# A change to a kernel

A Trainium2 kernel in raw Bass. Each change is traced through the code before it is run; then its result is given, and at the end why.

## The inputs

From the reference program:

~~~python
D_MODEL = 1024
BATCH = 1
SEQ = 512
DEPTH = 2
DEC_BATCH = 1
DEC_SEQ = 32
PAST_LEN = 128
CHUNK = 64
N_PAIRS = DEPTH // 2
EPS = 1e-6
NEG_INF = -1e30
ROPE_THETA = 500000.0
HEAD_DIM = 64
ROT_DIM = HEAD_DIM // 4
Q_BLOCK = 128
POOL_WINDOWS = (2, 4, 8, 16)
POOL_GROUP = D_MODEL // 8
D_A = len(POOL_WINDOWS) * POOL_GROUP
POOL_STATE = max(POOL_WINDOWS) - 1
H_B = D_MODEL // 128
HKV_B = 2
GQA_B = H_B // HKV_B
WINDOW = 128
WIN_CHUNKS = WINDOW // CHUNK
D_B = H_B * HEAD_DIM
D_EVEN_IN = D_A + D_B + 2 * HKV_B * HEAD_DIM
H_C = 4
DK_C = 64
DV_C = 128
GATE_RANK = 16
GATE_NORM = 16.0
D_CQK = H_C * DK_C
D_C = H_C * DV_C
H_D = 4
HD_D = 64
D_D = H_D * 2 * HD_D
D_ODD_IN = 2 * D_CQK + 2 * D_C + GATE_RANK + 3 * D_D
D_FF = 2816
CONV_W = 3
kernel_name = 'hybrid_streaming_encoder_step'
_drawn_inputs = setup_inputs
def setup_inputs(seed: int = 0) -> dict:
    key = jax.random.key(seed)
    ks = iter(list(jax.random.split(key, 32)))
    def nrm(shape, scale):
        return scale * jax.random.normal(next(ks), shape, jnp.float32)
    def gain(shape):
        return 1.0 + 0.05 * jax.random.normal(next(ks), shape, jnp.float32)
    swa_rows = min(WINDOW, PAST_LEN)
    return {
        'x_prompt': nrm((BATCH, SEQ, D_MODEL), 1.0),
        'x_sample': nrm((DEC_BATCH, DEC_SEQ, D_MODEL), 1.0),
        'cache_pool': nrm((N_PAIRS, DEC_BATCH, POOL_STATE, D_A), 1.0),
        'cache_swa_k': nrm((N_PAIRS, DEC_BATCH, swa_rows, HKV_B, HEAD_DIM), 1.0),
        'cache_swa_v': nrm((N_PAIRS, DEC_BATCH, swa_rows, HKV_B, HEAD_DIM), 1.0),
        'state_gla': nrm((N_PAIRS, DEC_BATCH, H_C, DK_C, DV_C), 0.5),
        'cache_diff_k': nrm((N_PAIRS, DEC_BATCH, PAST_LEN, H_D, 2, HD_D), 1.0),
        'cache_diff_v': nrm((N_PAIRS, DEC_BATCH, PAST_LEN, H_D, 2 * HD_D), 1.0),
        'cache_ffn_conv': nrm((DEPTH, DEC_BATCH, CONV_W - 1, D_FF), 1.0),
        'norm_mix_w': gain((DEPTH, D_MODEL)),
        'norm_ffn_w': gain((DEPTH, D_MODEL)),
        'final_norm_w': gain((D_MODEL,)),
        'even_w_in': nrm((N_PAIRS, D_MODEL, D_EVEN_IN), D_MODEL ** -0.5),
        'pool_w': nrm((N_PAIRS, len(POOL_WINDOWS), POOL_GROUP, POOL_GROUP), POOL_GROUP ** -0.5),
        'pool_scale': gain((N_PAIRS, D_A)),
        'swa_sinks': nrm((N_PAIRS, H_B), 1.0),
        'even_w_out': nrm((N_PAIRS, D_A + D_B, D_MODEL), (D_A + D_B) ** -0.5),
        'odd_w_in': nrm((N_PAIRS, D_MODEL, D_ODD_IN), D_MODEL ** -0.5),
        'gla_w_gate2': nrm((N_PAIRS, GATE_RANK, D_CQK), GATE_RANK ** -0.5),
        'gla_b_gate': nrm((N_PAIRS, D_CQK), 0.1),
        'gla_norm_w': gain((N_PAIRS, DV_C)),
        'diff_lambda': nrm((N_PAIRS, 4, HD_D), 0.1),
        'diff_norm_w': gain((N_PAIRS, 2 * HD_D)),
        'odd_w_out': nrm((N_PAIRS, D_C + D_D, D_MODEL), (D_C + D_D) ** -0.5),
        'ffn_w_up': nrm((DEPTH, D_MODEL, 2 * D_FF), D_MODEL ** -0.5),
        'ffn_conv_w': nrm((DEPTH, CONV_W, D_FF), 0.5),
        'ffn_conv_b': nrm((DEPTH, D_FF), 0.02),
        'ffn_w_down': nrm((DEPTH, D_FF, D_MODEL), D_FF ** -0.5),
    }
def setup_inputs(seed=0):
    import zlib
    import numpy as np
    out = dict(_drawn_inputs(seed))
    spreads = {}
    factors = {'swa_sinks': 8.0, 'gla_norm_w': 3.62, 'diff_norm_w': 3.914, 'ffn_conv_b': 3.719}
    for name, (base, spread) in spreads.items():
        noise = np.random.default_rng([zlib.crc32(name.encode()), seed]).standard_normal(out[name].shape)
        drawn = base * np.exp(spread * noise) if base else spread * noise
        out[name] = jnp.asarray(drawn.astype(out[name].dtype))
    for name, factor in factors.items():
        out[name] = (out[name] * factor).astype(out[name].dtype)
    return out
~~~

## The kernel

This version passes the check below. Parts that the changes do not touch are left out, as marked.

~~~python
import math
from contextlib import ExitStack
import concourse.bass as bass
import numpy as np
from concourse import mybir
F32 = mybir.dt.float32
F32R = mybir.dt.float32r
BF16 = mybir.dt.bfloat16
ALU = mybir.AluOpType
ACT = mybir.ActivationFunctionType
AX = mybir.AxisListType
P = 128
D, SEQ, SMP, PAST = 1024, 512, 32, 128
T = SEQ + SMP
HALF = T // 2
KC = D // P
FF = 2816
FC = FF // P
CHUNK = 64
EPS = 1e-6
NEG = -1e30
LAMBDA_INIT = 0.8 - 0.6 * math.exp(-0.3 * 1)
POOL_W = (2, 4, 8, 16)
PS = 15
UE = PS + SEQ + PS + SMP
GE = 2 + SEQ + 2 + SMP
CO = SEQ + 2 + SMP
KEYS = SEQ + PAST + SMP
THETA, ROT = 500000.0, 16
EVEN_IN, ODD_IN, OUT, UP, DOWN_PARTS = 10, 25, 8, 2 * FC, 3
DOWN = KC * DOWN_PARTS
S_EVEN_OUT = EVEN_IN
S_UP = [EVEN_IN + OUT, 0]
S_DOWN = [S_UP[0] + UP, 0]
S_ODD_IN = S_DOWN[0] + DOWN
S_ODD_OUT = S_ODD_IN + ODD_IN
S_UP[1] = S_ODD_OUT + OUT
S_DOWN[1] = S_UP[1] + UP
NSLAB = S_DOWN[1] + DOWN
RING, RAW = 4, 2
COLS = {}
# ... lines 42 to 47 left out
NCONST = _at
ODD_CHUNKS = (["cr"] + ["cq"] * 2 + ["ck"] * 2 + ["cv"] * 4 + ["dv"] * 4 + ["cg"] * 4 + ["dk"] * 4 + ["dq"] * 4)
EVEN_CHUNKS = ["u"] * 4 + ["v", "k"] + ["q"] * 4
V_KW0, V_ALL = 9, 11
T_STATES = [2, 4, 6, 8, 9]
X_ODD = 3 * KC
NEVEN, NODD, NOUT = 5, 4, 23
PARTNER = [(k + 8) % 16 if k < 16 else k for k in range(32)]
GLA_SLOT0 = 14
TILES = [(t * P, P if t < 4 else SMP) for t in range(5)]
def build(nc, io):
    ctx = ExitStack()
    with ctx:
        base = 16512
        top = [base]
        def at(name, shape, dt, offset):
            return nc.alloc_sbuf_tensor_at(name, shape, dt, offset=offset)
        def sb(name, shape, dt=F32):
            size = int(np.prod(shape[1:])) * (2 if dt == BF16 else 4)
            size = (size + 31) // 32 * 32
            t = at(name, shape, dt, top[0])
            top[0] += size
            return t
# ... lines 71 to 99 left out
        def const(name, *shape):
            a, b = COLS[name]
            v = consts[:, a:b]
            if len(shape) == 2:
                v = v.rearrange("p (a b) -> p a b", a=shape[0])
            if len(shape) == 3:
                v = v.rearrange("p (a b c) -> p a b c", a=shape[0], b=shape[1])
            return v
# ... lines 108 to 111 left out
        def region(prefix, start, end):
            here = [start]
            def take(name, shape):
                t = at(prefix + name, shape, F32, here[0])
                here[0] += (int(np.prod(shape[1:])) * 4 + 31) // 32 * 32
                assert here[0] <= end, name
                return t
            return take
# ... lines 120 to 161 left out
        psum = ctx.enter_context(nc.psum_tensor("psum", [P, 8, 512], F32))
        def pair(k):
            return psum[:, 2 * k:2 * k + 2, 0:HALF]
        def pieces(k):
            return [(psum[:, 2 * k, 0:HALF], 0, HALF),
                    (psum[:, 2 * k + 1, 0:SEQ - HALF], HALF, SEQ - HALF),
                    (psum[:, 2 * k + 1, SEQ - HALF:HALF], SEQ, SMP)]
        def halves(v):
            return v.rearrange("p (h t) -> p h t", h=2)
        def sem(name):
            return ctx.enter_context(nc.semaphore(name))
# ... lines 173 to 205 left out
        EU = [(b, g) for b in range(5) for g in range(2)]
        OU = [(b, h) for b in range(5) for h in range(4)]
        def even_block(b):
            if b == 4:
                return (SEQ, SMP), (SEQ, PAST + SMP), [("cache", P), (4, SMP)]
            lo = max(b - 1, 0)
            return (b * P, P), (lo * P, (b + 1 - lo) * P), [(t, P) for t in range(lo, b + 1)]
        def odd_block(b):
            if b == 4:
                return (SEQ, SMP), (SEQ, PAST + SMP), [("cache", P), (4, SMP)]
            return (b * P, P), (0, (b + 1) * P), [(t, P) for t in range(b + 1)]
        def s_even(u):
            b = u % 2
            return psum[:, 2 * b:2 * b + 2, :].rearrange("p c (h k) -> p (c h) k", h=2)
        class Order:
            def __init__(self, eng, own):
                self.eng, self.own, self.n = eng, own, {}
                self.last = None
            def __call__(self, ins, sem_=None):
                s = self.own if sem_ is None else sem_
                ins.then_inc(s, 1)
                self.n[s.name] = self.n.get(s.name, 0) + 1
                self.last = (s, self.n[s.name])
                return self.n[s.name]
            def wait(self):
                self.eng.wait_ge(*self.last)
        def settle(eng):
            eng.wait_ge(in_const, 16)
# ... lines 234 to 237 left out
            def load(s, r):
                sp.dma_start(w_raw[:, r], io["weights"][s]).then_inc(in_w[r], 16)
# ... lines 240 to 258 left out
            def split(i, k, first=False):
                s = RING * i + k
                pool.wait_ge(in_w[k % RAW], (RING // RAW) * 16 * i + 16 * (k // RAW + 1))
                if not first:
                    pool.wait_ge(ticks, 1)
                    pool.wait_ge(slab_done, s - RING + 1)
                    pool.tensor_tensor(tick[:, :], tick[:, :], tick[:, :], ALU.mult).then_inc(ticks, 1)
                pool.tensor_scalar(w_hi[:, k], w_raw[:, k % RAW], 1.0, 0.0, ALU.mult, ALU.add).then_inc(w_hi_done, 1)
                pool.wait_ge(w_hi_done, s + 1)
                pool.tensor_tensor(w_lo[:, k], w_raw[:, k % RAW], w_hi[:, k].bitcast(F32),
                                   ALU.subtract).then_inc(w_ready, 1)
# ... lines 270 to 277 left out
        def _(pe):
            def tiles(acc, s, pairs, first, last):
                for n, (kt, xh, xl) in enumerate(pairs):
                    wh = w_hi[:, s % RING, kt * P:(kt + 1) * P]
                    wl = w_lo[:, s % RING, kt * P:(kt + 1) * P]
                    for half in range(2):
                        cols = slice(half * HALF, (half + 1) * HALF)
                        out = psum[:, 2 * acc + half, 0:HALF]
                        pe.matmul(out, wh, xh[:, cols], start=first and n == 0, stop=False)
                        pe.matmul(out, wh, xl[:, cols], start=False, stop=False)
                        ins = pe.matmul(out, wl, xh[:, cols], start=False, stop=last and n == len(pairs) - 1)
                return ins
            def h_tiles(c0, c1):
                return [(c, h_hi[:, c], h_lo[:, c]) for c in range(c0, c1)]
            def total(n, acc):
                pe.wait_ge(sum_add, KC * (n + 1))
                for half in range(2):
                    ins = pe.matmul(psum[:, 2 * acc + half, 0:HALF], ones, sumsq[:, half * HALF:(half + 1) * HALF],
                                    start=True, stop=True)
                ins.then_inc(sum_ready, 1)
            def in_projection(n_norm, s0, ev0, chunks, side):
                for n in range(chunks):
                    pe.wait_ge(w_ready, s0 + n + 1)
                    if n >= 2:
                        pe.wait_ge(evac, ev0 + n - 1)
                    for c in range(KC):
                        if n == 0:
                            pe.wait_ge(h_ready, KC * n_norm + c + 1)
                        ins = tiles(2 + n % 2, s0 + n, h_tiles(c, c + 1), c == 0, c == KC - 1)
                    ins.then_inc(slab_done, 1)
                    side(n)
            def out_chunk(s, m, acc, yh, yl, c0):
                pe.wait_ge(w_ready, s + 1)
                part = [(4 * (m % 2) + c, yh[:, c0 + c], yl[:, c0 + c]) for c in range(4)]
                tiles(acc, s, part, True, True).then_inc(slab_done if m % 2 else mid_done, 1)
            def ffn(layer, n_norm, upd0):
                s0, d0, f0 = S_UP[layer], S_DOWN[layer], FC * layer
                def up(i, k, fresh=False):
                    pe.wait_ge(w_ready, RING * i + (s0 + k + 1))
                    if not fresh:
                        pe.wait_ge(y_f if k % 2 else gate_out, 2 * i + (f0 + k // 2 - 1))
                    tiles(k, s0 + k, h_tiles(0, KC), True, True).then_inc(slab_done, 1)
# ... lines 320 to 373 left out
            def even_scores(u):
                b, g = EU[u]
                (q0, nq), (k0, nk), _ = even_block(b)
                if u < 2:
# ... lines 378 to 382 left out
                S = s_even(u)
# ... lines 384 to 393 left out
            even_scores(1)
            for u, (b, g) in enumerate(EU):
                (q0, nq), _, runs = even_block(b)
                pe.wait_ge(p_norm, u + 1)
# ... lines 398 to 412 left out
                for kb, (t, kn) in enumerate(runs):
                    v = e_vc[0:kn, 64 * g:64 * g + 64] if t == "cache" else e_v[0:kn, t, 64 * g:64 * g + 64]
                    ins = pe.matmul(psum[64 * g:64 * g + 64, 4, 0:4 * nq], v, probsT[u % 2][0:kn, kb, 0:4 * nq],
                                    start=kb == 0, stop=kb == len(runs) - 1)
                ins.then_inc(o_ready, 1)
                if u + 2 < len(EU):
                    even_scores(u + 2)
            pe.wait_ge(y_lo_done, 9)
# ... lines 421 to 427 left out
            def turn(n, src, waits):
                for s, v in waits:
                    pe.wait_ge(s, v)
                for t, (c, w) in enumerate(TILES):
                    ins = pe.transpose(psum[0:w, t // 4, (t % 4) * P:(t % 4 + 1) * P], src[:, c:c + w], ident)
                ins.then_inc(turned, 1)
# ... lines 434 to 514 left out
            def odd_scores(u):
                b, h = OU[u]
                (q0, nq), (k0, nk), _ = odd_block(b)
                if u < 2:
# ... lines 519 to 523 left out
                for c in range(2):
                    rows = slice(64 * c, 64 * c + 64)
                    S = psum[0:nq, 2 * (u % 2) + c, 0:nk]
# ... lines 527 to 533 left out
            odd_scores(1)
            for u, (b, h) in enumerate(OU):
                (q0, nq), _, runs = odd_block(b)
                pe.wait_ge(p_norm, 10 + u + 1)
# ... lines 538 to 551 left out
                for kb, (t, kn) in enumerate(runs):
                    v = d_vc[0:kn, h * P:(h + 1) * P] if t == "cache" else o_dv[0:kn, t, h * P:(h + 1) * P]
                    ins = pe.matmul(psum[:, 4, h * nq:(h + 1) * nq], v, probsT[u % 2][0:kn, 0, kb * nq:(kb + 1) * nq],
                                    start=kb == 0, stop=kb == len(runs) - 1)
                ins.then_inc(o_ready, 1)
                if u + 2 < len(OU):
                    odd_scores(u + 2)
                if h == 3:
# ... lines 560 to 571 left out
        def _(ac):
            o = Order(ac, act)
            loop = [None]
            def square(c, n, i=None):
                if i is not None:
                    settle(ac)
                o(ac.activation(sq[:, c % 2], x[:, c] if i is None else x[:, 4 * i + c], ACT.Square), sq_ready)
            def norm(n, acc):
                ac.wait_ge(sum_ready, n + 1)
                o(ac.activation(halves(rstd), pair(acc), ACT.Sqrt, bias=eps, scale=1.0 / D), rms_ready)
                if n < 4:
                    for c in range(KC):
                        ac.wait_ge(h_f, KC * n + c + 1)
                        o(ac.activation(h_hi[:, c], sq[:, c % 2], ACT.Copy), h_hi_done)
            def group_copy(dst, acc, gap):
                for n, (src, c, w) in enumerate(pieces(acc)):
                    at_ = c + gap + (gap if c >= SEQ else 0)
                    ins = ac.activation(dst[:, at_:at_ + w], src, ACT.Copy)
                return ins
            def dma(dst, src, s):
                ac.dma_start(dst, src).then_inc(s, 16)
# ... lines 593 to 619 left out
            def out_squares(n, upd0):
                for m in range(KC):
                    ac.wait_ge(x_upd, upd0 + m + 1)
                    ac.wait_ge(sum_add, KC * n + m - 1)
                    square(m, n)
            dma(consts[:, :], io["consts"], in_const)
            dma(e_wpool[:, :, :], io["pool_w"], in_even)
            dma(e_vc[:, :], io["swa_v"], in_even)
            dma(e_rope[:, :, :], io["rope"], in_even)
            dma(e_kT[:, SEQ:SEQ + PAST], io["swa_k"], in_even)
            dma(e_u[:, :, PS + SEQ:2 * PS + SEQ], io["pool_past"], in_even)
            ac.wait_ge(in_x, 16)
            for c in range(KC):
                if c >= 2:
                    ac.wait_ge(sum_add, c - 1)
                square(c, 0)
            ac.wait_ge(in_const, 16)
            norm(0, 0)
            for n, kind in enumerate(EVEN_CHUNKS):
                ac.wait_ge(slab_done, n + 1)
                acc = 2 + n % 2
                if kind == "u":
                    group_copy(e_u[:, n], acc, PS).then_inc(evac, 1)
                elif kind == "v":
                    ac.activation(halves(e_vT[:, :]), pair(acc), ACT.Copy).then_inc(evac, 1)
                else:
                    if n >= 7:
                        ac.wait_ge(rope_done, n - 6)
                    ac.activation(halves(ez[:, n % 2]), pair(acc), ACT.Copy).then_inc(evac, 1)
                if n == 5:
                    ac.wait_ge(turned, 1)
                    ac.activation(e_v[:, 0:4], psum[:, 0, :].rearrange("p (t f) -> p t f", t=4), ACT.Copy)
                    ac.activation(e_v[0:SMP, 4], psum[0:SMP, 1, 0:P], ACT.Copy).then_inc(v_out, 1)
                if n >= 6:
                    g = n - 6
                    ac.wait_ge(side_mm, g + 1)
                    ac.activation(halves(y_hi[:, g]), pair((g + 1) % 2), ACT.Copy,
                                  scale=const("pool_scale")[:, g:g + 1]).then_inc(y_hi_done, 1)
            dma(io["pool_new"][:, :, 0], e_u[:, :, SEQ:SEQ + PS], out_done)
            dma(io["pool_new"][:, :, 1], e_u[:, :, UE - PS:UE], out_done)
            ac.wait_ge(v_out, 1)
            dma(io["swa_v_new"][0], e_v[:, 3], out_done)
            dma(io["swa_v_new"][1, 0:P - SMP], e_vc[SMP:P, :], out_done)
            dma(io["swa_v_new"][1, P - SMP:P], e_v[0:SMP, 4], out_done)
            ac.wait_ge(rope_done, 1)
            dma(io["swa_k_new"][:, 0], e_kT[:, SEQ - P:SEQ], out_done)
            dma(io["swa_k_new"][:, 1], e_kT[:, KEYS - P:KEYS], out_done)
            def even_exp(u):
                b, g = EU[u]
                (_, nq), (_, nk), _ = even_block(b)
                sm = small[0:nq, u % 2]
                ac.wait_ge(negm, u + 1)
                if u >= 2:
                    ac.wait_ge(p_turned, u - 1)
                S = s_even(u)
                for j in range(4):
                    o(ac.activation(probs[u % 2][0:nq, j * 256:j * 256 + nk], S[0:nq, j, 0:nk], ACT.Exp,
                                    bias=sm[:, 4 + j:5 + j], scale=0.125, accum_out=sm[:, 8 + j:9 + j]))
                ac.activation(sm[:, 16:20], sm[:, 12:16], ACT.Exp).then_inc(e_ready, 1)
            even_exp(0)
            for u, (b, g) in enumerate(EU):
                (q0, nq), _, runs = even_block(b)
                if u + 1 < len(EU):
                    even_exp(u + 1)
                ac.wait_ge(p_turned, u + 1)
                if u >= 2:
                    ac.wait_ge(o_ready, u - 1)
                for kb, (_, kn) in enumerate(runs):
                    ins = ac.activation(probsT[u % 2][0:kn, kb, 0:4 * nq], psum[0:kn, 2 * (u % 2) + kb, 0:4 * nq],
                                        ACT.Copy)
                ins.then_inc(pT_out, 1)
                if g == 1:
                    ac.wait_ge(o_ready, u + 1)
                    ac.activation(h_hi[:, 4:8, q0:q0 + nq], psum[:, 4, 0:4 * nq].rearrange("p (j q) -> p j q", j=4),
                                  ACT.Copy).then_inc(y_hi_done, 1)
            out_squares(1, KC)
            norm(1, 0)
            ac.wait_ge(out_done, 16 * 7)
            ffn(0, 1, 2 * KC)
            ac.wait_ge(x_upd, 3 * KC)
            dma(o_wg[0:16, :], io["gate_w"], in_odd)
            dma(o_rope[:, :, :], io["rope"], in_odd)
            dma(o_lp[:, :], io["lambda"], in_odd)
            dma(o_s_in[:, :], io["state"], in_odd)
            dma(io["tails"][:, 0], tails[:, :, :], out_done)
            norm(2, 2)
            for n, kind in enumerate(ODD_CHUNKS):
                ac.wait_ge(slab_done, S_ODD_IN + n + 1)
                acc = 2 + n % 2
                src = pair(acc)
                if kind == "cr":
                    ac.activation(halves(o_cr[0:16, :]), src[0:16], ACT.Copy).then_inc(evac, 1)
                elif kind == "cq":
                    ac.activation(halves(o_q[:, n - 1]), src, ACT.Copy, scale=0.125).then_inc(evac, 1)
                elif kind == "ck":
                    ac.activation(halves(o_k[:, n - 3]), src, ACT.Copy).then_inc(evac, 1)
                elif kind == "cg":
                    ac.activation(halves(o_sg[:, n - 13]), src, ACT.Silu).then_inc(evac, 1)
                else:
                    if 7 <= n < 13:
                        ac.wait_ge(turned, n - 5)
                    elif n in (17, 18):
                        ac.wait_ge(turned, 9)
                    elif n > 18:
                        ac.wait_ge(rope_done, 5 + n - 18)
                    ac.activation(halves(oz[:, n % 2]), src, ACT.Copy).then_inc(evac, 1)
                if n == 0:
                    ac.wait_ge(lam_sum, 1)
                    ac.activation(lam[:, 2:4], lam[:, 0:2], ACT.Exp).then_inc(lam_exp, 1)
                if n == 2:
                    for j in range(2):
                        gt = gate_tmp[j]
                        ac.wait_ge(gate_z, j + 1)
                        o(ac.activation(gt[:, 1], gt[:, 1], ACT.Exp, scale=-1.0))
                        o.wait()
                        ac.activation(gt[:, 1], gt[:, 1], ACT.Ln, bias=1.0).then_inc(gate_l, 1)
                if n == 3:
                    for j in range(2):
                        gt = gate_tmp[j]
                        ac.wait_ge(cum_ready, j + 1)
                        o(ac.activation(gt[:, 0], gt[:, 2], ACT.Exp, scale=1.0 / 16))
                        o(ac.activation(gt[:, 3], gt[:, 2], ACT.Exp, scale=-1.0 / 16))
                        ac.activation(gt[:, 1], gt[:, 1], ACT.Exp, scale=1.0 / 16).then_inc(decays, 1)
                if 6 <= n < 14:
                    dst, h = (o_cv, n - 6) if n < 10 else (o_dv, n - 10)
                    ac.wait_ge(turned, n - 4)
                    o(ac.activation(dst[:, 0:4, h * P:(h + 1) * P],
                                    psum[:, 0, :].rearrange("p (t f) -> p t f", t=4), ACT.Copy))
                    ac.activation(dst[0:SMP, 4, h * P:(h + 1) * P], psum[0:SMP, 1, 0:P], ACT.Copy).then_inc(v_out, 1)
                if n == 12:
                    ac.wait_ge(side_mm, 6)
                    ac.activation(o_kw[:, 0:4].rearrange("p (c t) f -> p c (t f)", c=2), psum[:, 2:4, :], ACT.Copy)\
                        .then_inc(v_out, 1)
                if n == 13:
                    ac.wait_ge(side_mm, 7)
                    ac.activation(o_kw[0:SMP, 4], psum[0:SMP, 2, 0:256], ACT.Copy).then_inc(v_out, 1)
                    ac.wait_ge(v_out, V_ALL)
                    dma(io["diff_v_new"][0:SEQ].rearrange("(t p) f -> p t f", p=P), o_dv[:, 0:4], out_done)
                    dma(io["diff_v_new"][SEQ:T], o_dv[0:SMP, 4], out_done)
                if n >= GLA_SLOT0:
                    k = n - GLA_SLOT0
                    t = (k - 1) // 2
                    if k % 2 == 1:
                        w = TILES[t][1]
                        ac.wait_ge(og_ready, t + 1)
                        if t >= 1:
                            ac.wait_ge(head_sum, t)
                        ac.activation(sq_h[:, 0:4 * w].rearrange("p (c n) -> p c n", c=2), psum[:, 2:4, 0:2 * w],
                                      ACT.Square).then_inc(hsq_ready, 1)
                    elif k >= 2:
                        c0, w = TILES[t]
                        ac.wait_ge(head_sum, t + 1)
                        o(ac.activation(r_h[:, 0:4 * w].rearrange("p (c n) -> p c n", c=2),
                                        psum[:, 2:4, 256:256 + 2 * w], ACT.Ln, bias=eps, scale=1.0 / P))
                        o.wait()
                        ac.activation(r_h[:, 0:4 * w], r_h[:, 0:4 * w], ACT.Exp, scale=-0.5).then_inc(hrms_ready, 1)
                        ac.wait_ge(head_y, t + 1)
                        ac.activation(y_hi[:, 0:4, c0:c0 + w], head_t[:, 0:4 * w].rearrange("p (e q) -> p e q", e=4),
                                      ACT.Copy).then_inc(y_hi_done, 1)
                if n == 14:
                    ac.wait_ge(gla_in, 2)
                    dma(d_kT[:, :, SEQ:SEQ + PAST], io["diff_k"], in_cache)
                    dma(d_vc[:, :], io["diff_v"], in_cache)
            dma(io["state_new"][:, 0], o_st[:, 0], out_done)
            dma(io["state_new"][:, 1], o_s_out[:, :], out_done)
            dma(io["diff_k_new"][:, :, 0:SEQ], d_kT[:, :, 0:SEQ], out_done)
            dma(io["diff_k_new"][:, :, SEQ:T], d_kT[:, :, SEQ + PAST:KEYS], out_done)
            def odd_exp(u):
                b, h = OU[u]
                (_, nq), (_, nk), _ = odd_block(b)
                sm = small[0:nq, u % 2]
                ac.wait_ge(negm, 10 + u + 1)
                if u >= 2:
                    ac.wait_ge(p_turned, 10 + u - 1)
                for c in range(2):
                    ins = ac.activation(probs[u % 2][0:nq, c * 512:c * 512 + nk], psum[0:nq, 2 * (u % 2) + c, 0:nk],
                                        ACT.Exp, bias=sm[:, 4 + c:5 + c], scale=0.125, accum_out=sm[:, 8 + c:9 + c])
                ins.then_inc(e_ready, 1)
            def odd_heads(b):
                (q0, nq), _, _ = odd_block(b)
                ac.wait_ge(head_sum, 5 + b + 1)
                o(ac.activation(r_h[:, 0:4 * nq], psum[:, 5, 0:4 * nq], ACT.Ln, bias=eps, scale=1.0 / P))
                o.wait()
                ac.activation(r_h[:, 0:4 * nq], r_h[:, 0:4 * nq], ACT.Exp, scale=-0.5).then_inc(hrms_ready, 1)
                ac.wait_ge(head_y, 5 + b + 1)
                ac.activation(h_hi[:, 4:8, q0:q0 + nq], head_t[:, 0:4 * nq].rearrange("p (h q) -> p h q", h=4),
                              ACT.Copy).then_inc(y_hi_done, 1)
            odd_exp(0)
            for u, (b, h) in enumerate(OU):
                (q0, nq), _, runs = odd_block(b)
                if u + 1 < len(OU):
                    odd_exp(u + 1)
                ac.wait_ge(p_turned, 10 + u + 1)
                ac.wait_ge(o_ready, 10 + u - 1)
                bank = psum[:, 2 * (u % 2), :]
                if b < 4:
                    n = len(runs) * P
                    ac.activation(probsT[u % 2][:, 0, 0:n], bank[:, 0:n], ACT.Copy).then_inc(pT_out, 1)
                else:
                    ac.activation(probsT[u % 2][:, 0, 0:nq], bank[:, 0:nq], ACT.Copy)
                    ac.activation(probsT[u % 2][0:SMP, 0, nq:2 * nq], bank[0:SMP, nq:2 * nq], ACT.Copy)\
                        .then_inc(pT_out, 1)
                if h == 3:
                    ac.wait_ge(o_ready, 10 + u + 1)
                    ac.wait_ge(head_sum, 5 + b)
                    ac.activation(sq_h[:, 0:4 * nq], psum[:, 4, 0:4 * nq], ACT.Square).then_inc(hsq_ready, 1)
                if h == 0 and b >= 1:
                    odd_heads(b - 1)
            odd_heads(4)
            out_squares(3, X_ODD + KC)
            norm(3, 0)
            ac.wait_ge(out_done, 16 * 14)
            ffn(1, 3, X_ODD + 2 * KC)
            dma(io["tails"][:, 1], tails[:, :, :], out_done)
            norm(4, 2)
        @block.vector
        def _(ve):
            o = Order(ve, vec)
            def clear_sum(n):
                if n:
                    ve.wait_ge(sum_ready, n)
                o(ve.memset(sumsq[:, :], 0.0))
            def add_square(c, n, i=0):
                ve.wait_ge(sq_ready, 4 * i + (KC * n + c + 1))
                ve.tensor_tensor(sumsq[:, :], sumsq[:, :], sq[:, c % 2], ALU.add).then_inc(sum_add, 1)
            def norm(n):
                ve.wait_ge(rms_ready, n + 1)
                o(ve.reciprocal(rstd[:, :], rstd[:, :]))
                o.wait()
                def low(c):
                    ve.wait_ge(h_hi_done, KC * n + c + 1)
                    ve.tensor_tensor(h_lo[:, c], sq[:, c % 2], h_hi[:, c].bitcast(F32), ALU.subtract).then_inc(h_ready, 1)
                for c in range(KC):
                    if c >= 2:
                        ve.wait_ge(h_ready, KC * n + c - 1)
                    ve.scalar_tensor_tensor(sq[:, c % 2], x[:, c], norm_w[:, n, c:c + 1], rstd[:, :],
                                            ALU.mult, ALU.mult).then_inc(h_f, 1)
                    if c:
                        low(c - 1)
                low(KC - 1)
            def add_out(slab, value, acc, m):
                ve.wait_ge(slab, value)
                ve.tensor_tensor(halves(x[:, m]), halves(x[:, m]), pair(acc), ALU.add).then_inc(x_upd, 1)
            def out_first(s0, m, mid0, upd0):
                if m >= 0:
                    add_out(slab_done if m % 2 else mid_done, (s0 if m % 2 else mid0) + m // 2 + 1, 3, m)
            def out_second(s0, mid0, upd0, n):
                for m in range(KC):
                    add_out(slab_done if m % 2 else mid_done, (s0 + 4 if m % 2 else mid0 + 4) + m // 2 + 1, 2 + m % 2, m)
                    add_square(m, n)
            def ffn(layer, n_norm, upd0):
                s0, d0, f0 = S_UP[layer], S_DOWN[layer], FC * layer
                def chunk(i, p):
                    f = 2 * i + p
                    one = slice(f, f + 1) if isinstance(i, int) else bass.ds(f, 1)
                    g, c = gate[p], conv[p]
                    def tap(j):
                        return conv_w[:, layer, one, j]
                    ve.wait_ge(gate_out, 2 * i + (f0 + p + 1))
                    settle(ve)
                    ve.tensor_copy(g[:, SEQ + 2:SEQ + 4].unsqueeze(1), conv_past[:, layer, one, :]).then_inc(vec, 1)
                    ve.tensor_copy(tails[:, one, 0:2], g[:, SEQ:SEQ + 2].unsqueeze(1)).then_inc(vec, 1)
                    ve.tensor_copy(tails[:, one, 2:4], g[:, GE - 2:GE].unsqueeze(1)).then_inc(vec, 1)
                    at_ = 12 * i + (vec0 + 6 * p)
                    ve.wait_ge(vec, at_ + 3)
                    ve.tensor_scalar(c[:, :], g[:, 0:CO], tap(0), None, ALU.mult).then_inc(vec, 1)
                    ve.wait_ge(vec, at_ + 4)
# ... lines 887 to 938 left out
            def rotate(z, swapped, rope, kT, qT_dst):
                o(ve.stream_shuffle(swapped, z, PARTNER))
                o.wait()
                o(ve.tensor_tensor(z, z, rope[:, 0], ALU.mult))
                o(ve.tensor_tensor(swapped, swapped, rope[:, 1], ALU.mult))
                o.wait()
                if kT is None:
                    o(ve.tensor_tensor(qT_dst, z, swapped, ALU.add), rope_done)
                else:
                    o(ve.tensor_tensor(kT[:, 0:SEQ], z[:, 0:SEQ], swapped[:, 0:SEQ], ALU.add))
                    o(ve.tensor_tensor(kT[:, SEQ + PAST:KEYS], z[:, SEQ:T], swapped[:, SEQ:T], ALU.add), rope_done)
            for n in range(EVEN_IN):
# ... lines 951 to 957 left out
                        dst = e_w[:, k % 2]
                        lo = 2 * w - 1
                        o.wait()
                        o(ve.tensor_tensor(dst[:, lo:UE], src[:, lo:UE], src[:, lo - w:UE - w], ALU.add))
                        src, w, k = dst, 2 * w, k + 1
                    o.wait()
                    o(ve.scalar_tensor_tensor(e_diff[:, n, 0:SEQ], src[:, PS:PS + SEQ], 1.0 / w, u[:, PS:PS + SEQ],
                                              ALU.mult, ALU.subtract))
                    o(ve.scalar_tensor_tensor(e_diff[:, n, SEQ:T], src[:, UE - SMP:UE], 1.0 / w, u[:, UE - SMP:UE],
                                              ALU.mult, ALU.subtract))
                    o.wait()
                    o(ve.tensor_tensor(e_diff[:, n, 0:16], src[:, PS:PS + 16],
                                       const("inv_count")[:, 16 * n:16 * n + 16], ALU.mult))
                    o.wait()
                    o(ve.tensor_tensor(e_diff[:, n, 0:16], e_diff[:, n, 0:16], u[:, PS:PS + 16], ALU.subtract),
                      diff_ready)
                if n >= 5:
                    ve.wait_ge(evac, n + 1)
                    if n > 5:
                        o.wait()
                    rotate(ez[:, n % 2], e_swap[:, :], e_rope, e_kT if n == 5 else None, e_qT[:, max(n - 6, 0)])
                if n >= 6:
                    g = n - 6
                    ve.wait_ge(y_hi_done, g + 1)
                    o(ve.scalar_tensor_tensor(halves(y_lo[:, g]), pair((g + 1) % 2), const("pool_scale")[:, g:g + 1],
                                              halves(y_hi[:, g]).bitcast(F32), ALU.mult, ALU.subtract), y_lo_done)
            def even_max(u):
                b, g = EU[u]
                (_, nq), (_, nk), _ = even_block(b)
                sm = small[0:nq, u % 2]
                sink = const("sinks")[0:nq, 4 * g:4 * g + 4]
                ve.wait_ge(s_ready, u + 1)
                o(ve.tensor_reduce(sm[:, 0:4], s_even(u)[0:nq, :, 0:nk], AX.X, ALU.max))
                o.wait()
                o(ve.scalar_tensor_tensor(sm[:, 0:4], sm[:, 0:4], 0.125, sink, ALU.mult, ALU.max))
                o.wait()
                o(ve.tensor_scalar(sm[:, 4:8], sm[:, 0:4], -1.0, None, ALU.mult))
                o(ve.tensor_tensor(sm[:, 12:16], sink, sm[:, 0:4], ALU.subtract), negm)
            def even_normalise(u):
                b, g = EU[u]
                (_, nq), (_, nk), _ = even_block(b)
                sm = small[0:nq, u % 2]
                ve.wait_ge(e_ready, u + 1)
                o(ve.tensor_tensor(sm[:, 20:24], sm[:, 8:12], sm[:, 16:20], ALU.add))
                o.wait()
                o(ve.reciprocal(sm[:, 20:24], sm[:, 20:24]))
                o.wait()
                pr = probs[u % 2][0:nq, :].rearrange("p (h k) -> p h k", h=4)[:, :, 0:nk]
                o(ve.tensor_tensor(pr, pr, sm[:, 20:24].unsqueeze(2).broadcast_to([nq, 4, nk]), ALU.mult), p_norm)
            def low(b, src):
                (q0, nq), _, _ = odd_block(b)
                o(ve.tensor_tensor(h_lo[:, 4:8, q0:q0 + nq], src, h_hi[:, 4:8, q0:q0 + nq].bitcast(F32),
                                   ALU.subtract), y_lo_done)
            def even_low(b):
                (_, nq), _, _ = even_block(b)
                ve.wait_ge(y_hi_done, 4 + b + 1)
                low(b, psum[:, 4, 0:4 * nq].rearrange("p (j q) -> p j q", j=4))
            even_max(0)
            for u, (b, g) in enumerate(EU):
                if u + 1 < len(EU):
                    even_max(u + 1)
                even_normalise(u)
                if g == 0 and b >= 1:
                    even_low(b - 1)
                if u <= KC:
                    out_first(S_EVEN_OUT, u - 1, 0, 0)
            even_low(4)
            clear_sum(1)
            o.wait()
            for m in range(KC):
                add_out(slab_done if m % 2 else mid_done, (S_EVEN_OUT + 4 if m % 2 else 4) + m // 2 + 1, 2 + m % 2, m)
                ve.wait_ge(sum_add, KC + m)
                add_square(m, 1)
            norm(1)
            ve.wait_ge(out_done, 16 * 7)
            ffn(0, 1, 2 * KC)
            norm(2)
            ve.wait_ge(in_odd, 16 * NODD)
            lp = o_lp[:, :].rearrange("p (a b d) -> p a b d", a=2, b=2)
            o(ve.tensor_tensor(lp[:, :, 0], lp[:, :, 0], lp[:, :, 1], ALU.mult))
            o.wait()
            o(ve.tensor_reduce(lam[:, 0:2], lp[:, :, 0], AX.X, ALU.add), lam_sum)
            o(ve.tensor_scalar(dnorm[:, :], const("diff_norm"), 1.0 - LAMBDA_INIT, None, ALU.mult))
            ve.wait_ge(lam_exp, 1)
            o(ve.tensor_tensor(lam[:, 4:5], lam[:, 2:3], lam[:, 3:4], ALU.subtract))
            o.wait()
            o(ve.tensor_scalar(lam[:, 5:6], lam[:, 4:5], LAMBDA_INIT, None, ALU.add))
            state_n = [0]
            for n in range(ODD_IN):
                if n == 1:
                    o.wait()
                    o(ve.memset(rstd[:, :], 1.0))
                    o.wait()
                    o(ve.memset(rstd[:, 0:SEQ].rearrange("p (n c) -> p n c", c=CHUNK)[:, :, 0:1], 0.0))
                    o(ve.memset(rstd[:, SEQ:SEQ + 1], 0.0))
                    o(ve.memset(o_st[:, 0], 0.0))
                    ve.wait_ge(side_mm, 5)
                    for j in range(2):
                        gt = gate_tmp[j]
                        o(ve.tensor_scalar(halves(gt[:, 0]), pair(j), const("b_gate")[:, j:j + 1], None, ALU.add))
                        o.wait()
                        o(ve.scalar_tensor_tensor(gt[:, 1], gt[:, 0], -1.0, gt[:, 0], ALU.mult, ALU.max), gate_z)
                if n == 2:
                    for j in range(2):
                        gt = gate_tmp[j]
                        ve.wait_ge(gate_l, j + 1)
                        o(ve.scalar_tensor_tensor(gt[:, 0], gt[:, 0], 0.0, gt[:, 1], ALU.min, ALU.subtract))
                        o.wait()
                        o(ve.tensor_tensor_scan(gt[:, 2], rstd[:, :], gt[:, 0], 0.0, ALU.mult, ALU.add))
                        o.wait()
                        for c0, nc_, w in ((0, SEQ // CHUNK, CHUNK), (SEQ, 1, SMP)):
                            cum = gt[:, 2, c0:c0 + nc_ * w].rearrange("p (n c) -> p n c", c=w)
                            last = cum[:, :, w - 1:w].broadcast_to([P, nc_, w])
                            ins = ve.tensor_tensor(gt[:, 1, c0:c0 + nc_ * w].rearrange("p (n c) -> p n c", c=w),
                                                   last, cum, ALU.subtract)
                            o(ins, cum_ready if c0 else None)
                if n == 4:
                    ve.wait_ge(evac, EVEN_IN + 5)
                    for j in range(2):
                        gt = gate_tmp[j]
                        ve.wait_ge(decays, j + 1)
                        o(ve.tensor_copy(elast[:, j, 0:8].unsqueeze(2),
                                         gt[:, 0, 0:SEQ].rearrange("p (n c) -> p n c", c=CHUNK)[:, :, CHUNK - 1:CHUNK]))
                        o(ve.tensor_copy(elast[:, j, 8:9], gt[:, 0, T - 1:T]))
                        o(ve.tensor_tensor(o_q[:, j], o_q[:, j], gt[:, 0], ALU.mult))
# ... lines 1083 to 1090 left out
                if n >= GLA_SLOT0:
# ... lines 1092 to 1102 left out
                        if t < 5:
                            c0, w = TILES[t]
                            ve.wait_ge(att_ready, t + 1)
                            o.wait()
                            o(ve.tensor_tensor(att_m[0:w, 0:4 * w].rearrange("k (p j q) -> k p j q", p=2, j=2),
                                               psum[0:w, 0:2, 0:2 * w].rearrange("k p (j q) -> k p j q", j=2),
                                               causal[0:w, 0:w].unsqueeze(1).unsqueeze(1).broadcast_to([w, 2, 2, w]),
                                               ALU.mult), att_out)
                            for cc in range(2 if t < 4 else 1):
                                n_ = 2 * t + cc
                                s_in = o_s_in if t == 4 else o_st[:, n_ % 4]
                                s_out = o_s_out if t == 4 else o_st[:, (n_ + 1) % 4]
                                o.wait()
                                for j in range(2):
                                    cols = slice(j * P, (j + 1) * P)
                                    o(ve.scalar_tensor_tensor(s_out[:, cols], s_in[:, cols], elast[:, j, n_:n_ + 1],
                                                              psum[:, cc, 256 + j * P:256 + (j + 1) * P],
                                                              ALU.mult, ALU.add), st_ready if j else None)
                    else:
                        t = (k - 1) // 2
                        c0, w = TILES[t]
                        ve.wait_ge(og_ready, t + 1)
                        ve.wait_ge(evac, EVEN_IN + 17)
                        ve.wait_ge(hsq_ready, t + 1)
                        for p in range(2):
                            o(ve.scalar_tensor_tensor(
                                head_t[:, 2 * w * p:2 * w * (p + 1)].rearrange("p (j q) -> p j q", j=2),
                                psum[:, 2 + p, 0:2 * w].rearrange("p (j q) -> p j q", j=2), const("gla_norm"),
                                o_sg[:, 2 * p:2 * p + 2, c0:c0 + w], ALU.mult, ALU.mult), og_read if p else None)
            def odd_max(u):
                b, h = OU[u]
                (_, nq), (_, nk), _ = odd_block(b)
                sm = small[0:nq, u % 2]
                ve.wait_ge(s_ready, 10 + u + 1)
                o(ve.tensor_reduce(sm[:, 0:2], psum[0:nq, 2 * (u % 2):2 * (u % 2) + 2, 0:nk], AX.X, ALU.max))
                o.wait()
                o(ve.tensor_scalar(sm[:, 4:6], sm[:, 0:2], -0.125, None, ALU.mult), negm)
            def odd_normalise(u):
                b, h = OU[u]
                (_, nq), (_, nk), _ = odd_block(b)
                sm = small[0:nq, u % 2]
                ve.wait_ge(e_ready, 10 + u + 1)
                o(ve.reciprocal(sm[:, 20:22], sm[:, 8:10]))
                o.wait()
                o(ve.tensor_tensor(sm[:, 22:23], sm[:, 21:22], lam[0:nq, 5:6], ALU.mult))
                o.wait()
                p0, p1 = probs[u % 2][0:nq, 0:nk], probs[u % 2][0:nq, 512:512 + nk]
                o(ve.tensor_scalar(p1, p1, sm[:, 22:23], None, ALU.mult))
                o.wait()
                o(ve.scalar_tensor_tensor(p0, p0, sm[:, 20:21], p1, ALU.mult, ALU.subtract), p_norm)
            def odd_heads(b):
                (_, nq), _, _ = odd_block(b)
                ve.wait_ge(hrms_ready, 5 + b + 1)
                o(ve.scalar_tensor_tensor(head_t[:, 0:4 * nq], psum[:, 4, 0:4 * nq], dnorm[:, :], r_h[:, 0:4 * nq],
                                          ALU.mult, ALU.mult), head_y)
                ve.wait_ge(y_hi_done, 14 + b + 1)
                low(b, head_t[:, 0:4 * nq].rearrange("p (h q) -> p h q", h=4))
            odd_max(0)
            for u, (b, h) in enumerate(OU):
                if u + 1 < len(OU):
                    odd_max(u + 1)
                odd_normalise(u)
                if h == 0 and b >= 1:
                    odd_heads(b - 1)
                if u % 2 == 1 and u // 2 < KC:
                    out_first(S_ODD_OUT, u // 2, KC, 0)
            odd_heads(4)
            ve.wait_ge(head_sum, 10)
            o(ve.memset(sumsq[:, :], 0.0))
            o.wait()
            for m in range(KC):
                add_out(slab_done if m % 2 else mid_done, (S_ODD_OUT + 4 if m % 2 else KC + 4) + m // 2 + 1, 2 + m % 2, m)
                ve.wait_ge(sum_add, 3 * KC + m)
                add_square(m, 3)
            norm(3)
            ve.wait_ge(out_done, 16 * 14)
            ffn(1, 3, X_ODD + 2 * KC)
            ve.wait_ge(rms_ready, 5)
            o(ve.reciprocal(rstd[:, :], rstd[:, :]))
            o.wait()
            for c in range(KC):
                ve.scalar_tensor_tensor(x[:, c], x[:, c], norm_w[:, 4, c:c + 1], rstd[:, :],
                                        ALU.mult, ALU.mult).then_inc(y_out, 1)
_INS = {"x": (P, KC, T), "weights": (NSLAB, P, 1024), "consts": (P, NCONST), "pool_w": (P, 4, P),
        "swa_v": (P, P), "rope": (P, 2, T), "swa_k": (P, P), "pool_past": (P, 4, PS), "gate_w": (16, 256),
        "lambda": (P, 256), "state": (P, 256), "diff_k": (P, 4, P), "diff_v": (P, 512)}
_OUTS = {"y": (P, KC * T), "pool_new": (P, 4, 2, PS), "swa_v_new": (2, P, P), "swa_k_new": (P, 2, P),
         "state_new": (P, 2, 256), "diff_k_new": (P, 4, T), "diff_v_new": (T, 512), "tails": (P, 2, FC, 4)}
def lay_out(i):
    f = {k: np.asarray(v) for k, v in i.items()}
    out = {}
    tok = np.concatenate([f["x_prompt"][0], f["x_sample"][0]])
    out["x"] = np.ascontiguousarray(tok.T.reshape(KC, P, T).transpose(1, 0, 2))
    w = np.zeros((NSLAB, P, KC, P), np.float32)
    def columns(m):
        return m.reshape(m.shape[0] // P, P, m.shape[1] // P, P).transpose(2, 1, 0, 3)
    e = f["even_w_in"][0]
    q = e[:, 512:1024].reshape(D, 2, 4, 64).transpose(0, 2, 1, 3).reshape(D, 512)
    w[0:EVEN_IN] = columns(np.concatenate([e[:, 0:512], e[:, 1152:1280], e[:, 1024:1152], q], 1))
    def out_slabs(m, s):
        for half in range(2):
            t = m[512 * half:512 * (half + 1)].reshape(4, P, 4, 2, P)
            w[s + 4 * half:s + 4 * half + 4] = t.transpose(2, 1, 3, 0, 4).reshape(4, P, KC, P)
    eo = f["even_w_out"][0]
    eo = np.concatenate([eo[0:512], eo[512:].reshape(2, 4, 64, D).transpose(1, 0, 2, 3).reshape(512, D)])
    out_slabs(eo, S_EVEN_OUT)
    oi = f["odd_w_in"][0]
    swap = [0, 2, 1, 3]
    heads = lambda m: m.reshape(D, 4, P)[:, swap].reshape(D, 512)
    cr = np.zeros((D, P), np.float32)
    cr[:, 0:16] = oi[:, 1536:1552]
    w[S_ODD_IN:S_ODD_OUT] = columns(np.concatenate(
        [cr, oi[:, 0:512], heads(oi[:, 512:1024]), oi[:, 2576:3088], heads(oi[:, 1024:1536]),
         oi[:, 2064:2576], oi[:, 1552:2064]], 1))
    oo = f["odd_w_out"][0]
    out_slabs(np.concatenate([oo[0:512].reshape(4, P, D)[swap].reshape(512, D), oo[512:]]), S_ODD_OUT)
    for n in range(2):
        up = columns(f["ffn_w_up"][n])
        w[S_UP[n]:S_UP[n] + UP:2] = up[0:FC]
        w[S_UP[n] + 1:S_UP[n] + UP:2] = up[FC:]
        down = columns(f["ffn_w_down"][n])
        for part in range(DOWN_PARTS):
            k = min(8, FC - 8 * part)
            w[S_DOWN[n] + part:S_DOWN[n] + DOWN:DOWN_PARTS, :, 0:k] = down[:, :, 8 * part:8 * part + k]
    out["weights"] = w.reshape(NSLAB, P, 1024)
    c = np.zeros((P, NCONST), np.float32)
    def put(name, v):
        c[:, COLS[name][0]:COLS[name][1]] = v
    def chunked(v):
        return v.reshape(-1, P).T
# ... lines 1233 to 1278 left out
    def g(n):
        s = slice(0, SEQ) if n == 0 else slice(SEQ, T)
        return (pool[n], k[n], v[n], st[n], dk[s][None, None], dv[s][None, None], ffn[n])
    return tuple(np.ascontiguousarray(a) for a in (y[None, 0:SEQ], y[None, SEQ:T], *g(0), *g(1)))
def kernel(**inputs):
    import concourse.bacc as bacc
    from concourse.bass_utils import run_bass_kernel_spmd
    nc = bacc.Bacc("TRN2", target_bir_lowering=False, num_devices=1)
    arrays = lay_out(inputs)
    io = {n: nc.dram_tensor(f"in_{n}", s, F32, kind="ExternalInput").ap() for n, s in _INS.items()}
    io |= {n: nc.dram_tensor(f"out_{n}", s, F32, kind="ExternalOutput").ap() for n, s in _OUTS.items()}
    build(nc, io)
    r = run_bass_kernel_spmd(nc, [{f"in_{n}": arrays[n] for n in _INS}], core_ids=[0])
    return take_out({n: r.results[0][f"out_{n}"] for n in _OUTS})
~~~

## The check

Each version is built for the chip and then run in the instruction-level simulator with its race detector on. The run must end, and the outputs must be finite and agree with the reference within bounds. A version can fail by a data race, a semaphore race, a deadlock, NaN or inf, wrong values, a read of memory that it has not written, or a refusal by the build. The simulator fills memory that was never written with NaN and refuses most reads of bytes that still belong to an earlier tile.

## Change 1, to the kernel above

~~~diff
--- before.py
+++ after.py
@@ -677,10 +677,9 @@
                                     bias=sm[:, 4 + j:5 + j], scale=0.125, accum_out=sm[:, 8 + j:9 + j]))
                 ac.activation(sm[:, 16:20], sm[:, 12:16], ACT.Exp).then_inc(e_ready, 1)
             even_exp(0)
+            even_exp(1)
             for u, (b, g) in enumerate(EU):
                 (q0, nq), _, runs = even_block(b)
-                if u + 1 < len(EU):
-                    even_exp(u + 1)
                 ac.wait_ge(p_turned, u + 1)
                 if u >= 2:
                     ac.wait_ge(o_ready, u - 1)
@@ -692,6 +691,8 @@
                     ac.wait_ge(o_ready, u + 1)
                     ac.activation(h_hi[:, 4:8, q0:q0 + nq], psum[:, 4, 0:4 * nq].rearrange("p (j q) -> p j q", j=4),
                                   ACT.Copy).then_inc(y_hi_done, 1)
+                if u + 2 < len(EU):
+                    even_exp(u + 2)
             out_squares(1, KC)
             norm(1, 0)
             ac.wait_ge(out_done, 16 * 7)
@@ -805,10 +806,9 @@
                 ac.activation(h_hi[:, 4:8, q0:q0 + nq], head_t[:, 0:4 * nq].rearrange("p (h q) -> p h q", h=4),
                               ACT.Copy).then_inc(y_hi_done, 1)
             odd_exp(0)
+            odd_exp(1)
             for u, (b, h) in enumerate(OU):
                 (q0, nq), _, runs = odd_block(b)
-                if u + 1 < len(OU):
-                    odd_exp(u + 1)
                 ac.wait_ge(p_turned, 10 + u + 1)
                 ac.wait_ge(o_ready, 10 + u - 1)
                 bank = psum[:, 2 * (u % 2), :]
@@ -825,6 +825,8 @@
                     ac.activation(sq_h[:, 0:4 * nq], psum[:, 4, 0:4 * nq], ACT.Square).then_inc(hsq_ready, 1)
                 if h == 0 and b >= 1:
                     odd_heads(b - 1)
+                if u + 2 < len(OU):
+                    odd_exp(u + 2)
             odd_heads(4)
             out_squares(3, X_ODD + KC)
             norm(3, 0)
@@ -1013,14 +1015,15 @@
                 ve.wait_ge(y_hi_done, 4 + b + 1)
                 low(b, psum[:, 4, 0:4 * nq].rearrange("p (j q) -> p j q", j=4))
             even_max(0)
+            even_max(1)
             for u, (b, g) in enumerate(EU):
-                if u + 1 < len(EU):
-                    even_max(u + 1)
                 even_normalise(u)
                 if g == 0 and b >= 1:
                     even_low(b - 1)
                 if u <= KC:
                     out_first(S_EVEN_OUT, u - 1, 0, 0)
+                if u + 2 < len(EU):
+                    even_max(u + 2)
             even_low(4)
             clear_sum(1)
             o.wait()
@@ -1158,14 +1161,15 @@
                 ve.wait_ge(y_hi_done, 14 + b + 1)
                 low(b, head_t[:, 0:4 * nq].rearrange("p (h q) -> p h q", h=4))
             odd_max(0)
+            odd_max(1)
             for u, (b, h) in enumerate(OU):
-                if u + 1 < len(OU):
-                    odd_max(u + 1)
                 odd_normalise(u)
                 if h == 0 and b >= 1:
                     odd_heads(b - 1)
                 if u % 2 == 1 and u // 2 < KC:
                     out_first(S_ODD_OUT, u // 2, KC, 0)
+                if u + 2 < len(OU):
+                    odd_max(u + 2)
             odd_heads(4)
             ve.wait_ge(head_sum, 10)
             o(ve.memset(sumsq[:, :], 0.0))
~~~

### Trace

1. The hunks, in diff order.
 - Hunk 1 (scalar block, even attention): adds `even_exp(1)` after `even_exp(0)` and removes the guarded `even_exp(u + 1)` from the head of the `EU` loop. It touches `probs`, `small`, PSUM banks 0-3 through `s_even`, and `negm`, `p_turned`, `e_ready`, `act`.
 - Hunk 2: adds the guarded `even_exp(u + 2)` at the tail of that loop, after the `if g == 1` block.
 - Hunk 3 (scalar, odd attention): adds `odd_exp(1)` and removes `odd_exp(u + 1)` from the loop head.
 - Hunk 4: adds `odd_exp(u + 2)` after the `odd_heads(b - 1)` line.
 - Hunk 5 (vector, even): adds `even_max(1)`, removes the head call, adds `even_max(u + 2)` after `out_first`. It touches `small`, `s_ready`, `negm`, `vec`.
 - Hunk 6 (vector, odd): the same for `odd_max`.
 No shape, buffer, semaphore or wait value is edited.

2. Hunks 1 and 2, run by hand. `EU` has 10 entries, u = 0..9. Let C(u) stand for the rest of the loop body: the `p_turned` wait, the `o_ready` wait, the `probsT` copies, and the `h_hi` copy when g is 1.
 Before: exp0; then trip 0 emits exp1, C0; trip 1 emits exp2, C1; trip 2 emits exp3, C2.
 After: exp0, exp1; then trip 0 emits C0, exp2; trip 1 emits C1, exp3; trip 2 emits C2, exp4.
 Flattened, before is exp0 exp1 C0 exp2 C1 exp3 C2; after is exp0 exp1 C0 exp2 C1 exp3 C2 exp4. The prefix agrees.
 Middle trip, u = 5: before has C4, exp6, C5, exp7; after has C4, exp6 (tail of trip 4), C5, exp7 (tail of trip 5). The order agrees.
 Last trips: before, trip 8 passes `u + 1 < 10` and emits exp9, C8; trip 9 fails the guard and emits C9. After, trip 7 passes `u + 2 < 10` and emits C7, exp9; trips 8 and 9 emit only C8 and C9. Both end C7 exp9 C8 C9. Each unit is exponentiated exactly once.

3. Suspicion: does anything sit between the loop's tail and the next head, so that the moved call crosses an instruction? The head of the next trip holds only `(q0, nq), _, runs = even_block(b)`, which emits nothing. The tail call follows the `if g == 1` block, whose last instruction is the `h_hi` activation with `y_hi_done`. That block is at loop-body level, and so is the added `if`. Nothing is crossed. The scalar loop is printed whole, so no omitted line can intervene.

4. Suspicion: could exp2 now run before its `p_turned` condition is reachable? In `even_exp(u)`, `ac.wait_ge(p_turned, u - 1)` at u = 2 asks for 1. C0 has already waited `p_turned` for 1. Then `negm` is awaited for 3, which the vector engine gives at max2. As max2 depends on the vector order, that order is checked in step 6. The wait travels inside the function, so no guard was lost with the removed call.

5. Hunks 3 and 4. `OU` has 20 entries. Before: exp0, exp1, C0, exp2, C1, ..., where C(u) ends in `if h == 0 and b >= 1: odd_heads(b - 1)`. Trip 4 (b = 1, h = 0) before: exp5, C4 with heads(0), then trip 5 exp6. After: trip 3 tail exp5, trip 4 C4 with heads(0), tail exp6. The order is again exp5, C4, heads0, exp6. Last trips: before, trip 18 emits exp19, C18, and trip 19 emits C19; after, trip 17 emits C17, exp19, then C18, C19. Afterwards `odd_heads(4)` follows C19 in both. For the first trip, `odd_exp(1)` skips its `p_turned` wait because u < 2, as it did from trip 0. `ac.wait_ge(o_ready, 10 + u - 1)` at u = 0 asks for 9 and still comes after exp1.

6. Hunk 5. Let N(u) be `even_normalise(u)`, then `even_low(b - 1)` if due, then `out_first`. Before: max0, max1, N0, max2, N1, .... After: max0, max1, N0, max2 (tail), N1, max3. For u = 2 (b = 1, g = 0): max3, normalise 2, low(0), `out_first(S_EVEN_OUT, 1, ...)`, then max4 in both. Last: max9 follows N7 in both (before at the head of trip 8, after at the tail of trip 7), then N8, N9, `even_low(4)`.
 Does max2 overwrite `small[:, 0]` while the exponentials of unit 0 still read it? N0 precedes it and waits `e_ready` for 1, incremented by exp0's final activation, which follows the four accumulating ones on the same queue; this is the same edge with the same instructions on either side.

7. Hunk 6. With N(u) holding `odd_normalise`, `odd_heads` and `out_first`: max0, max1, N0, max2, N1, ..., N17, max19, N18, N19 in both versions. For u = 4, heads(0) lies between normalise 4 and max6 both ways. At u = 15, `out_first(S_ODD_OUT, 7, ...)` precedes max17 in both: before, max17 opens trip 16; after, it closes trip 15.

8. Suspicion: do the builder-side counters shift? `Order` keeps `self.n` and `self.last`, updated per call. As the calls occur in the same sequence, each `o.wait()` names the same semaphore and value. At the first `o.wait()` inside `odd_max(1)` the preceding call is that function's own `tensor_reduce`, so the wait targets it.
 The other counter risk is literal `vec` values in `chunk` such as `at_ + 3`, based on `vec0`, whose definition is among the omitted lines; since the number and order of `vec` increments are unchanged, it cannot move.

9. Suspicion: can a Python name leak? `even_exp`, `odd_exp`, `even_max` and `odd_max` unpack `b`, `g`/`h`, `nq`, `nk`, `sm` as locals, and `ins` in `odd_exp` is local. The tail calls therefore do not disturb the loop's `q0`, `runs` or `ins`, which are rebound at the next head. `even_max(1)` indexes `EU[1]` and `odd_max(1)` indexes `OU[1]`; both exist, and u + 2 is guarded.

10. Deadlock across engines: the tensor engine is untouched, and its `even_scores`/`odd_scores` waits are partly left out. Since neither scalar nor vector emits a different stream, the set of waits and increments facing it is the same, whatever those lines hold. No operand or memory placement is new, so no build rule, PSUM bank pairing or uninitialised read is introduced.

11. Weighing: every hunk rotates a software-pipelined loop without changing the emitted order. The riskiest-looking move is `even_max(u + 2)` reusing `small[:, u % 2]`, closed by `ve.wait_ge(e_ready, u + 1)` in `even_normalise(u)`, which still precedes it. The forecast is that the version passes the check.

Verdict before the run: it passes the check (chance of passing: 98 in 100).

### Result

The version passed the check.

## Why change 1 passed

A near version deadlocked:

~~~text
DeadlockException: Deadlock detected!
simulate(): machine quiescent with 54 timeline(s) still parked — deadlock:
  core 0 I-220: parked on SemWait { wait: SyncWait { sync_type: semaphore, id: 110, ant_name: Some("slab_done"), wait_mode: sem_ge_reg, wait_value: None, wait_reg: Some("Pool_tmp_217") }, receive_overhead_ns: 35 }
  core 0 I-4115: parked on SemWait { wait: SyncWait { sync_type: semaphore, id: 154, ant_name: Some("head_y"), wait_mode: sem_ge_imm, wait_value: Some(6), wait_reg: None }, receive_overhead_ns: 29 }
[cut]
~~~

From that version to this one:

~~~diff
--- before.py
+++ after.py
@@ -824,8 +824,8 @@
                     ac.wait_ge(head_sum, 5 + b)
                     ac.activation(sq_h[:, 0:4 * nq], psum[:, 4, 0:4 * nq], ACT.Square).then_inc(hsq_ready, 1)
+                if h == 0 and b >= 1:
+                    odd_heads(b - 1)
                 if u + 2 < len(OU):
                     odd_exp(u + 2)
-                if h == 0 and b >= 1:
-                    odd_heads(b - 1)
             odd_heads(4)
             out_squares(3, X_ODD + KC)
~~~

The order of instructions on every engine is unchanged: each tail call at u + 2 lands where the next head would have issued it. The place that could most easily have broken is the scalar odd tail, where `odd_heads(b - 1)` must stay ahead of `odd_exp(u + 2)`.

At u = 4 (b = 1, h = 0) vector issues normalise 4, `odd_heads(0)`, then `odd_max(6)`. Its `odd_heads(0)` begins with `ve.wait_ge(hrms_ready, 5 + b + 1)`, value 6, which only scalar's `odd_heads(0)` supplies. Scalar's `odd_exp(6)` waits `negm` for 17, which `odd_max(6)` supplies. In this version scalar meets `odd_heads(0)` first, so `hrms_ready` reaches 6, vector answers with `head_y`, and `negm` follows.

The near version put `odd_exp(u + 2)` first: `negm` 17 then waits on vector, and vector waits on `hrms_ready` behind it, a cycle. The message's `head_y` wait for 6 is the tensor engine's `pe.wait_ge(head_y, 5 + b)` at b = 1, among the lines left out; scalar's `odd_heads(0)` waits for the same value but stands behind `odd_exp(6)`. The printed part does not show the `negm` wait. The Pool wait on `slab_done` is likely downstream. The rule, that a wait must not precede the increment it indirectly needs, comes from the code.

On a chip. No chip run of this version is shown, and a pass in the simulator leaves that open.

The trace in hindsight. The forecast was right. Step 5 decided it for the scalar side, with step 7 for vector: it found exp5, C4, heads0, exp6 in both versions, and that order is what the near version broke. Two details are wrong, and neither decides anything: step 4 places the `negm` wait after the `p_turned` wait, while `even_exp` waits `negm` first, and step 9 has `ins` rebound at the loop head, while the `for kb` loop in the even body rebinds it. Step 11 ranked `even_max(u + 2)` as riskiest, while the fragile place was the odd tail; the order argument still covered it, but the cycle through `hrms_ready` and `negm` was not traced. Step 10 leaned on the tensor engine's partly omitted lines only to say its partners are unchanged, and step 8 on `vec0`, which is not printed; the pass is consistent with both and settles them for this build.

To carry over. When a software-pipelined call moves from a loop's head to the previous tail, check that it stays after every block there that hands work to another engine, and follow the other engine's order to see whether the moved call's wait depends on that block.
